# A change to a kernel

A Trainium2 kernel in raw Bass. Each change is traced through the code before it is run; then its result is given, and at the end why.

## The inputs

From the reference program:

~~~python
D_MODEL = 1024
BATCH = 1
SEQ = 256
DEPTH = 2
D_CONV = D_MODEL // 2
D_POOL = D_MODEL // 2
CONV_K = 31
POOL_WINDOWS = (2, 4, 8, 16)
N_POOL_GROUPS = len(POOL_WINDOWS)
POOL_GROUP = D_POOL // N_POOL_GROUPS
POOL_OUT_GROUP = D_MODEL // N_POOL_GROUPS
N_BRANCHES = 2
D_IN = 2 * D_CONV + D_POOL + N_BRANCHES * D_MODEL
N_EXPERT_GROUPS = 4
EXPERTS_PER_GROUP = 8
N_EXPERTS = N_EXPERT_GROUPS * EXPERTS_PER_GROUP
TOP_K = 2
D_EXPERT = D_MODEL // 4
N_MOD = 6
EPS = 1e-6
HEAD_DIM = 64
N_HEADS = D_MODEL // HEAD_DIM
SWA_Q_HEADS = N_HEADS // 2
SWA_KV_HEADS = max(1, SWA_Q_HEADS // 4)
MOBA_HEADS = N_HEADS - SWA_Q_HEADS
SWA_WIDTH = SWA_Q_HEADS * HEAD_DIM
SWA_KV_WIDTH = SWA_KV_HEADS * HEAD_DIM
MOBA_WIDTH = MOBA_HEADS * HEAD_DIM
MIX_WIDTH = SWA_WIDTH + MOBA_WIDTH
IN_COLS = SWA_WIDTH + 2 * SWA_KV_WIDTH + 3 * MOBA_WIDTH
SWA_WINDOW = 128
SWA_BLOCK = 128
MOBA_BLOCK = 256
MOBA_TOPK = 3
MOBA_Q_CHUNK = 128
T5_BUCKETS = 32
T5_MAX_DIST = 128
N_MOD_2 = 9
def setup_inputs(seed=0):
    out = dict(first_inputs(seed))
    for name, value in second_inputs(seed + 1).items():
        if name != "x":
            out[name + "_2"] = value
    return out
def setup_inputs(seed=0):
    import zlib
    import numpy as np
    out = dict(_drawn_inputs(seed))
    spreads = {}
    factors = {'conv_b': 4.547,
     'conv_ln_g': 3.743,
     'conv_ln_b': 7.085,
     'b_conv_out': 5.677,
     'b_router_group': 27.118,
     'b_router_expert': 6.597,
     'mix_b_in_2': 5.396,
     'attn_sinks_2': 4.4,
     'group_gain_2': 7.184,
     'ada_b_2': 2.836}
    for name, (base, spread) in spreads.items():
        noise = np.random.default_rng([zlib.crc32(name.encode()), seed]).standard_normal(out[name].shape)
        drawn = base * np.exp(spread * noise) if base else spread * noise
        out[name] = __import__('jax').numpy.asarray(drawn.astype(out[name].dtype))
    for name, factor in factors.items():
        out[name] = (out[name] * factor).astype(out[name].dtype)
    return out
~~~

## The kernel

This version passes the check below. Parts that the changes do not touch are left out, as marked.

~~~python
import itertools
import math
from contextlib import ExitStack
import numpy as np
import concourse.bass as bass
from concourse import mybir
F32 = mybir.dt.float32
F32R = mybir.dt.float32r
ALU = mybir.AluOpType
ACT = mybir.ActivationFunctionType
X = mybir.AxisListType.X
P = 128
T = 256
D = 1024
KD = D // P
TH = T // P
L = 2
EPS = 1e-6
K_ORDER = [0, 4, 1, 5, 2, 6, 3, 7]
QUARTERS = [(0, 0), (1, 0), (0, 1), (1, 1)]
# ... lines 21 to 31 left out
NH = 16
# ... lines 33 to 37 left out
UNITS_FF = 2816 // 256
RING = 4
BUF = 3 * KD * 256
COLS = 768
AC = COLS // P
ARENA = 10560
WINDOWS_MAX = T // P
SLOTS = GRP * P
AHEAD = 3
WIN_1 = [3, 6, 7, 10, 11]
ADA_1 = [None] * AHEAD + [4, 5, 8, 9, 12]
BRANCH_1, OUT_1 = 14, [15, 18]
AHEAD_1 = [13, 16, 17]
EXPERT_1 = [19 + e for e in range(32)]
UNITS_1 = 48
# ... lines 53 to 60 stand in the diff
SPLITS = 3
PIECES_FF = 6 * UNITS_FF
HIGHS = 4
# ... lines 64 to 72 left out
ROWS_2 = dict(ada=(0, 72), pre=(72, 24), post=(96, 24))
NR_2 = 120
ROWS_3 = dict(q=(0, 4), k=(4, 1), qb=(5, 4), kb=(9, 4), gain=(13, 8))
NR_3 = 21
# ... lines 77 to 89 stand in the diff
        return self[name]
def build(nc, a, out, scratch):
    with ExitStack() as ctx:
# ... lines 93 to 96 left out
        ring = sb("ring", [P, RING, BUF])
# ... lines 98 to 106 left out
        bias = sb("bias", [P, NH, T])
# ... lines 108 to 111 left out
        ones = sb("ones", [P, P])
        eps = sb("eps", [P, 1])
# ... lines 114 to 116 left out
        mod = sb("mod", [P, 72])
        gs = sb("gs", [P, KD])
# ... lines 119 to 126 left out
        before = sb("before", [P, P])
        ahead = sb("ahead", [P, AHEAD * AC])
        cnext = sb("cnext", [P, KD])
# ... lines 130 to 133 left out
        ps = ctx.enter_context(nc.psum_tensor("ps", [P, 8, 512], F32))
        wsp = nc.alloc_sbuf_tensor_at("wsp", [P, SPLITS, 2, PIECE], F32R, offset=arena_at)
        at = arena_at + 4 * SPLITS * 2 * PIECE
        hsp = nc.alloc_sbuf_tensor_at("hsp", [P, 2, KD, T], F32R, offset=at)
# ... lines 138 to 146 left out
        ga, at = carve(0, KD, T)
        gb, at = carve(at, KD, T)
        vpad, at = carve(at, KC, PAD + T)
        cv, at = carve(at, KC, T)
        sg, at = carve(at, KC, T)
        upad, at = carve(at, KC, UPAD + T)
        w1, at = carve(at, KC, UPAD + T)
        w2, at = carve(at, KC, UPAD + T)
        assert at <= ARENA
        hg, at = carve(0, WINDOWS_MAX, KD * SLOTS)
        hg = hg.rearrange("p w (k s) -> p w k s", k=KD)
        yg, at = carve(at, WINDOWS_MAX, D)
        gselT, at = carve(at, WINDOWS_MAX, GRP * T)
        gselT = gselT.rearrange("p w (g t) -> p w g t", g=GRP)
        actT, at = carve(at, 2, WINDOWS_MAX * 2 * P)
# ... lines 162 to 164 left out
        hth = nc.alloc_sbuf_tensor_at("hth", [P, TH, D], F32R, offset=silu_at)
        htl = nc.alloc_sbuf_tensor_at("htl", [P, TH, D], F32R, offset=arena_at + 4 * (ARENA + KD * T))
        gsel_r = nc.alloc_sbuf_tensor_at("gsel_r", [P, WINDOWS_MAX, TH, SLOTS], F32R,
                                         offset=arena_at + 4 * WINDOWS_MAX * KD * SLOTS)
        gsel = gsel_r[:].bitcast(F32)
# ... lines 170 to 180 left out
        xt = x[:].rearrange("p k t -> p (k t)").rearrange("p (h d) -> p h d", h=TH)
        diag = std[:, 0:TH * P].rearrange("p (h n) -> p h n", h=TH)
        ysum, ypart, yroot, yinv = (std[:, 256 + 4 * i:260 + 4 * i] for i in range(4))
        xsum, xpart, xroot, xinv = (std[:, 272 + 4 * i:276 + 4 * i] for i in range(4))
# ... lines 185 to 188 left out
        spread, gate_row = tA_flat[:, 0:D], tA_flat[:, D:2 * D]
        sqs = tA_flat[:, 0:D].rearrange("p (t n) -> p t n", t=4)
        ytok = arena[:, 8192:8192 + TH * D].rearrange("p (h d) -> p h d", h=TH)
        atok = h.rearrange("p k t -> p (k t)").rearrange("p (h d) -> p h d", h=TH)
        junk = nc.alloc_sbuf_tensor_at("junk", [P, TH, 2, 512], F32, offset=silu_at)
        def xT(k):
            return ps[:, 2 + k // 2, k % 2 * T:(k % 2 + 1) * T]
        def yps(hf, dh):
            return ps[:, 4 + 2 * hf + dh, :]
        def wide_cols(dh):
            return slice(512 * dh, 512 * dh + 512)
        qa, at = carve(0, 4, T)
        ka, at = carve(at, 1, T)
        va, at = carve(at, TH, P)
        qb, at = carve(at, 4, T)
        kb, at = carve(at, 4, T)
        vb, at = carve(at, TH, 2 * T)
        yT, at = carve(at, KD, T)
        sc, at = carve(at, 4, 2 * 384)
# ... lines 208 to 218 left out
        S = Named(**{n: s for n, s in zip(NAMES, cleared)})
        act_own, dve_own, pool_own, pe_own = cleared[-4:]
# ... lines 221 to 228 left out
            def wait(self):
                self.eng.wait_ge(self.s, self.n)
# ... lines 231 to 235 left out
        def wait_landed(eng, blk, l, unit, extra=0, parts=(0, 1)):
            for part in parts:
                eng.wait_ge(landed[unit % RING][part], (turn(blk, l, unit) + extra + 1) * (32, 16)[part])
        def release(eng, unit, parts=(0, 1)):
# ... lines 240 to 243 left out
        def units_in(u):
            return u - 1 if u >= AHEAD else 1
        def boundary(eng, own, n, clears=False):
# ... lines 247 to 281 left out
        def split_part(slot, part, n, view=None):
# ... lines 283 to 290 left out
        def _(sp):
# ... lines 292 to 302 left out
            def ada_unit(blk, l, w, u, extra=0, col=None):
                unit = (ADA_1, ADA_2)[blk][u]
                acquire(blk, l, unit, extra)
                ada_columns(unit, w, l, slice(u * COLS, (u + 1) * COLS) if col is None else bass.ds(col, COLS))
# ... lines 307 to 338 left out
            def ffn_unit(l, f, unit, e, extra=0):
                acquire(1, l, unit, extra, (0,))
                for g, w in enumerate((a.ffn_w_gate_2, a.ffn_w_up_2)):
                    send(unit, g, w3(unit)[:, g], w[bass.ds(l, 1), f, :, bass.ds(e * 256, 256)].rearrange(
                        "a (k p) n -> p (a k) n", p=P))
                acquire(1, l, unit, extra, (1,))
                send(unit, 2, wdown(unit), a.ffn_w_down_2[bass.ds(l, 1), f, bass.ds(e * 256, 256), :].rearrange(
                    "a (k p) n -> p (a k) n", p=P))
# ... lines 347 to 440 left out
            for l in range(L):
# ... lines 442 to 448 left out
                def put(dst, src):
                    sp.dma_start(dst, src).then_inc(small[1], 16)
# ... lines 451 to 467 left out
                def next_layer(u):
                    unit = AHEAD_2[u]
                    acquire(1, l, unit)
                    if l < L - 1:
                        ada_columns(unit, a.ada_w_2, l + 1, slice(u * COLS, (u + 1) * COLS))
                    else:
                        sp.sem_inc(landed[unit % RING][0], 32)
# ... lines 475 to 490 stand in the diff
            sp.dma_start(rows[:, 0, :], xt[:, 0, :]).then_inc(fin, 16)
            for dh in range(2):
                sp.wait_ge(S.px, 4 * last_sums + 3 + dh)
                sp.dma_start(rows[:, 1, wide_cols(dh)], xt[:, 1, wide_cols(dh)]).then_inc(fin, 16)
            sp.wait_ge(fin, 16 * 3)
        @block.tensor
        def _(pe):
# ... lines 498 to 510 left out
            def ada_sum(n, slot, bank, col=0):
                pe.wait_ge(S.ada_acc, n + 1)
                for c in range(AC):
                    last = mm(ps[:, bank, col + c:col + c + 1], acc[:, slot, c * P:(c + 1) * P], ones[:, 0:1],
                              start=True, stop=True)
                last.then_inc(S.ada_sum, 1)
# ... lines 517 to 522 left out
            def thrice(dst, slot, n, w, v_hi, v_lo, start, stop):
                hi, lo = (w(split_part(slot, part, n)) for part in range(2))
# ... lines 525 to 527 left out
            def gate_up(at, count, ready=None):
                for q in range(4):
                    pe.wait_ge(S.wlo, count + q + 1)
                    for k in (2 * q, 2 * q + 1):
                        if ready is not None:
                            pe.wait_ge(S.hl, ready + k + 1)
                        for c in range(2):
                            for g in range(2):
                                last = thrice(ps[:, c, g * T:(g + 1) * T], (at + q) % SPLITS, q,
                                              lambda w: w[:, g, k % 2, c * P:(c + 1) * P],
                                              hsp[:, 0, k, :], hsp[:, 1, k, :],
                                              start=(k == 0 and g == 0), stop=(k == KD - 1))
                    last.then_inc(S.wused, 1)
# ... lines 541 to 567 left out
                def up(e, j0, j1):
                    unit = EXPERT_1[e]
                    if j0 == 0:
                        if nw == 2:
                            wait_landed(pe, 0, l, unit, parts=(0,))
                        need = e - 1 if nw == 1 else e
                        if need > 0:
                            pe.wait_ge(S.act, need)
                    g = e // EPG
                    for j in range(j0, j1):
                        n = up_piece(e, j)
                        if nw == 1:
                            pe.wait_ge(S.wlo, n + 1)
                        for k in (2 * j, 2 * j + 1):
                            if nw == 1:
                                hi, lo = (hsg[:, part, k, g * P:(g + 1) * P] for part in range(2))
                                w_hi = high_piece(n % HIGHS, j)[:, :, k % 2, :]
                                w_lo = low_piece(unit, j)[:, :, k % 2, :]
                                dst = ps[:, e % 2, :]
                                mm(dst, hi, w_hi, start=(k == 0), stop=False)
                                mm(dst, lo, w_hi, start=False, stop=False)
                                last = mm(dst, hi, w_lo, start=False, stop=(k == KD - 1))
                            else:
                                for w in range(nw):
                                    last = mm(ps[:, w, :], hg[:, w, k, g * P:(g + 1) * P], w3(unit)[:, 0:2, k, :],
                                              start=(k == 0), stop=(k == KD - 1))
                        last.then_inc(S.wused, 1)
# ... lines 595 to 682 left out
            with pe.Fori(0, L) as l:
# ... lines 684 to 796 left out
                def gather(nw):
                    for w in range(nw):
# ... lines 799 to 806 left out
                        for k in range(KD):
# ... lines 808 to 814 left out
                            for part, src in enumerate((hth, htl)):
                                dst = ps[:, 2 * (k % 2) + part if nw == 1 else k % 4, :]
# ... lines 817 to 849 left out
            for hf in range(TH):
                for k in range(KD):
                    last = pe.transpose(yps(hf, k // 4)[:, k % 4 * P:(k % 4 + 1) * P], x[:, k, hf * P:(hf + 1) * P],
                                        ident[:])
                    if k % 4 == 3:
                        last.then_inc(S.yq, 1)
            pe.wait_ge(rows_in, (L + 1) * (16 * ROW_LOADS))
            vectors(NR_2, NR_3, bank=1)
            def keep_warm():
                for _ in range(WARM):
                    mm(ps[:, 0, 0:P], ones[:], ident[:], start=True, stop=True)
            def turn_x(j):
                for hf in range(TH):
                    pe.wait_ge(S.dx, TH * j + hf + 1)
                    for k in range(KD):
                        last = mm(xT(k)[:, hf * P:(hf + 1) * P], xt[:, hf, k * P:(k + 1) * P], diag[:, hf, :],
# ... lines 866 to 877 stand in the diff
                    F, j0, gate = 2 * l + f, 3 * l + 2 * f, 3 * l + 2 * f
                    base, pb, more = UNITS_FF * F, PIECES_FF * F, f and l < L - 1
                    def dn(e, at, count, done, first=False, final=False):
                        pe.wait_ge(S.act, done)
                        down(at, count, (base + e) % 2, first, final)
                    keep_warm()
# ... lines 884 to 916 stand in the diff
                    if f:
                        continue
                    keep_warm()
                    turn_x(j0 + 1)
                    pe.wait_ge(S.ada_mod, units_in(10) + MODS * l)
                    def evicted(s, n):
                        pe.wait_ge(s, n)
                    def pair(bank, unit, g, c0):
# ... lines 925 to 943 left out
                    project(ps[:, 2, 0:T], lambda k: w3(m0)[:, 2, k, 0:P], hk)
                    for hf in range(TH):
# ... lines 946 to 953 stand in the diff
                        if i < SWA:
                            r = HD * (i // 4)
# ... lines 956 to 971 left out
                    def turn_pair(t):
                        pe.wait_ge(A.p, t + 1)
                        if t == 0:
                            pe.wait_ge(S.ada_mod, units_in(11) + MODS * l)
# ... lines 976 to 1081 left out
        def _(eng):
# ... lines 1083 to 1185 left out
            with eng.Fori(0, L) as l:
# ... lines 1187 to 1200 left out
                for i in range(6, 14):
                    eng.wait_ge(S.proj, i + 1)
                    gate, j = (ga, i - 6) if i < 10 else (gb, i - 10)
# ... lines 1204 to 1216 left out
                for c in range(KC):
                    eng.wait_ge(S.lnz, c + 1)
                    act_(cv[:, c, :], cv[:, c, :], ACT.Silu, bias=row(vA, ROWS_1, "ln_b", c),
                         scale=row(vA, ROWS_1, "ln_g", c)).then_inc(S.lns, 1)
# ... lines 1221 to 1232 left out
                for hf in range(TH):
                    act_(hth[:, hf, :], htok[:, hf, :], ACT.Identity).then_inc(S.hth, 1)
# ... lines 1235 to 1246 left out
                with eng.Else():
                    experts(l, 1, early=True)
                    second_exp()
                    gather(1)
# ... lines 1251 to 1289 stand in the diff
                    F, j0, gate = 2 * l + f, 3 * l + 2 * f, 3 * l + 2 * f
                    base, pb, units = UNITS_FF * F, PIECES_FF * F, (FFN_2A, FFN_2B)[f]
                    step = 2 - f
# ... lines 1293 to 1308 stand in the diff
                    hi(5, 1, 1)
                    gate_silu(base % 2, pb + 4)
                    hi(6, 1, 2)
                    high_act(base % 2, base + 1)
# ... lines 1313 to 1315 left out
                    gate_silu((base + 1) % 2, pb + 8)
# ... lines 1317 to 1320 left out
                    with eng.Fori(0, 2) as i:
                        for j in range(4):
# ... lines 1323 to 1325 left out
                            gate_silu((base + j) % 2, i * 24 + pb + 14 + 6 * j)
                            hi(16 + 6 * j, 3 + j, 0, i)
                            high_act((base + j) % 2, i * 4 + base + 3 + j, i * 24 + pb + 10 + 6 * j)
# ... lines 1329 to 1344 stand in the diff
                    table(ACT.Exp)
                    eng.wait_ge(S.ada_mod, units_in(6) + MODS * l)
                    eng.wait_ge(S.xT, 3 * (j0 + 1) + 2)
                    for k in range(4):
                        act_(h[:, k, :], xT(k), ACT.Identity, scale=gs[:, k:k + 1],
                             bias=mod[:, 24 + k:25 + k]).then_inc(A.ha, 1)
                    def evict(n):
                        dst, c0, bank, name = ((qa, 0, 0, "q"), (qa, 2, 1, "q"), (ka, 0, 2, "k"), (qb, 0, 3, "qb"),
                                               (kb, 0, 0, "kb"), (qb, 2, 1, "qb"), (kb, 2, 3, "kb"))[n]
                        eng.wait_ge(A.mm, n + 1)
                        for c in range(1 if name == "k" else 2):
                            last = act_(dst[:, c0 + c, :], ps[:, bank, c * T:(c + 1) * T], ACT.Identity,
                                        bias=row(vB, ROWS_3, name, c0 + c))
                        last.then_inc(A.qk, 1)
                    def softmax(i):
                        st = stat[:, i % 4, :]
                        eng.wait_ge(A.nm, i + 1)
                        for n, cols in enumerate((slice(0, T), slice(T, 384))):
                            for a in range(2):
                                at = 2 * n + a
                                last = act_(sc[:, i % 4, a, cols], sc[:, i % 4, a, cols], ACT.Exp,
                                            bias=st[:, 4 + at:5 + at], accum_out=st[:, 8 + at:9 + at])
# ... lines 1367 to 1369 left out
                    def result(t):
# ... lines 1371 to 1373 left out
                        act_(sqs[:, t % 4, :], ps[:, VALUE_BANK, 0:T], ACT.Square).then_inc(A.sqv, 1)
                        act_(yT[:, t, :], ps[:, VALUE_BANK, 0:T], ACT.Identity,
                             scale=row(vB, ROWS_3, "gain", t)).then_inc(A.y, 1)
                    def keep_local(q):
                        hf, dh = QUARTERS[q]
                        eng.wait_ge(A.mm, 10 + q)
# ... lines 1380 to 1387 stand in the diff
                    evict(4)
                    softmax(1)
# ... lines 1390 to 1403 left out
                    table(ACT.Sqrt)
# ... lines 1405 to 1407 left out
                    keep_local(2)
                    result(7)
# ... lines 1410 to 1416 stand in the diff
            own = Own(eng, dve_own)
            def ada_unit(blk, l, unit, n, slot, cond, extra=0, k0=0, k1=KD):
                w = wada(unit)
                if k0 == 0:
                    wait_landed(eng, blk, l, unit, extra)
                    if isinstance(n, int) and n >= 2:
                        eng.wait_ge(S.ada_sum, n - 1)
                for k in range(k0, k1):
                    if k == 0:
                        last = v_.tensor_scalar(acc[:, slot, :], w[:, 0, :], cond[:, 0:1], None, ALU.mult)
                    else:
                        eng.wait_ge(S.ada_part, n * (KD - 1) + k)
                        last = v_.scalar_tensor_tensor(acc[:, slot, :], w[:, k, :], cond[:, k:k + 1],
                                                       acc[:, slot, :], ALU.mult, ALU.add)
                    last.then_inc(S.ada_part if k < KD - 1 else S.ada_acc, 1)
                if k1 == KD:
                    eng.wait_ge(S.ada_acc, n + 1)
                    release(eng, unit)
            def ada_mod(u, bias_at, bank, sums_before=0):
                eng.wait_ge(S.ada_sum, u - AHEAD + 1 + sums_before)
                v_.tensor_tensor(mod[:, bass.ds(u * AC, AC)], ps[:, bank, 0:AC], vA[:, bass.ds(u * AC + bias_at, AC)],
                                 ALU.add).then_inc(S.ada_mod, 1)
# ... lines 1439 to 1447 stand in the diff
            def gains(scale_at, gain):
                own(v_.scalar_tensor_tensor(gs[:], mod[:, scale_at:scale_at + KD], 1.0, gain, ALU.add, ALU.mult))
            def normalize(n):
                own.wait()
                eng.wait_ge(S.rstd, n + 1)
                for k in range(KD):
                    v_.scalar_tensor_tensor(h[:, k, :], x[:, k, :], gs[:, k:k + 1], rstd[:, 0:T], ALU.mult, ALU.mult
                                            ).then_inc(S.hn, 1)
            def low(at, count, unit, n):
                eng.wait_ge(S.whi, count + 1)
                v_.tensor_tensor(split_part(at % SPLITS, 1, n), piece(unit, n), split_part(at % SPLITS, 0, n, F32),
                                 ALU.subtract).then_inc(S.wlo, 1)
                if n in (3, 5):
                    eng.wait_ge(S.wlo, count + 1)
                    release(eng, unit, (n // 4,))
            def product(slot, count):
                eng.wait_ge(S.sil, count)
                v_.tensor_tensor(silu[:, slot, :, :], silu[:, slot, :, :], ps[:, 0:2, T:2 * T], ALU.mult
                                 ).then_inc(S.prod, 1)
            def low_act(slot, count):
                eng.wait_ge(S.ph, count)
# ... lines 1469 to 1731 left out
            def gate_spread(gate_at, factor, gain_at):
                own.link(v_.scalar_tensor_tensor(gpost, mod[:, gate_at:gate_at + KD], factor,
                                                 vA[:, gain_at:gain_at + KD], ALU.mult, ALU.mult))
                v_.tensor_tensor(spread.rearrange("p (k q) -> p k q", k=KD),
                                 ident[:].unsqueeze(1).to_broadcast([P, KD, P]),
                                 gpost.unsqueeze(2).to_broadcast([P, KD, P]), ALU.mult).then_inc(S.dg, 1)
            def scale_x(j, hf):
                eng.wait_ge(S.xsd, TH * j + hf + 1)
                own.link(v_.reciprocal(xinv[:, hf:hf + 1], xroot[:, hf:hf + 1]))
                v_.tensor_scalar(diag[:, hf, :], ident[:], xinv[:, hf:hf + 1], None, ALU.mult).then_inc(S.dx, 1)
# ... lines 1742 to 1764 stand in the diff
            eng.wait_ge(S.ada_mod, units_in(2))
            gains(8, vA[:, 72:80])
            eng.wait_ge(first_in, 16 * 8)
            eng.wait_ge(S.yq, 4)
            for hf in range(TH):
                invert_y(0, hf)
                for dh in range(2):
                    v_.scalar_tensor_tensor(xt[:, hf, wide_cols(dh)], yps(hf, dh), yinv[:, hf:hf + 1],
                                            fin_row[:, wide_cols(dh)], ALU.mult, ALU.mult).then_inc(S.px, 1)
            for hf in range(TH):
                scale_x(0, hf)
            for l in range(L):
# ... lines 1777 to 1779 left out
                for f in range(2):
                    F, j0 = 2 * l + f, 3 * l + 2 * f
                    base, pb, units, more = UNITS_FF * F, PIECES_FF * F, (FFN_2A, FFN_2B)[f], f and l < L - 1
                    def lo(at, e, n, i=None):
                        low(at, pb + at if i is None else i * 24 + pb + at, units[e], n)
                    def ada_now(k0, k1, j=0, i=None):
                        if f == 0:
                            n, extra = (j, 0) if i is None else (i * 4 + j, i * 2)
                            ada_unit(1, l, ADA_2[AHEAD + j], n + 12 * l, j % 2, c2, extra, k0, k1)
# ... lines 1789 to 1802 stand in the diff
                                         ALU.mult, ALU.add).then_inc(S.hn, 1)
                    def low_tokens(k):
# ... lines 1805 to 1838 stand in the diff
                            ada_now(0, 2, j, i)
                            lo(13 + 6 * j, 2 + j, 3, i)
                            ada_now(2, 5, j, i)
# ... lines 1842 to 1864 stand in the diff
                        gains(8, vA[:, 72:80])
                    elif f == 0:
                        ada_unit(1, l, ADA_2[11], 8 + 12 * l, 0, c2, 0, 0, 5)
# ... lines 1868 to 1875 stand in the diff
                    for k in range(4, KD):
                        v_.tensor_scalar(h[:, k, :], xT(k), gs[:, k:k + 1], mod[:, 24 + k:25 + k],
                                         ALU.mult, ALU.add).then_inc(A.hv, 1)
                    gate_spread(40, 1.0, 104)
                    ada_unit(1, l, ADA_2[11], 8 + 12 * l, 0, c2, 0, 5, KD)
# ... lines 1881 to 1888 left out
                    def add_values(hf):
                        eng.wait_ge(A.mm, 8 + hf)
                        v_.tensor_tensor(vb[:, hf, :], ps[:, hf, :], vbias[:, P:], ALU.add).then_inc(A.vv, 1)
                    def front(i):
# ... lines 1893 to 1898 left out
                        v_.scalar_tensor_tensor(sc[:, i % 4, :, T:384], ps[:, 4:6, T:384], HD ** -0.5,
                                                bias[:, 2 * i:2 * i + 2, P:T], ALU.mult, ALU.add).then_inc(A.sc, 1)
# ... lines 1901 to 1911 left out
                    def sums(t):
# ... lines 1913 to 1942 left out
                    if l < L - 1:
                        ada_unit(1, l, AHEAD_2[0], 9, 1, cnext, 0, 0, 3)
                    else:
                        wait_landed(eng, 1, l, AHEAD_2[0])
                        release(eng, AHEAD_2[0])
                    eng.wait_ge(A.gsd, 1)
                    own.link(v_.reciprocal(ginv, groot))
                    for q, (hf, dh) in enumerate(QUARTERS):
# ... lines 1951 to 1958 stand in the diff
                        hf, dh = QUARTERS[q]
                        eng.wait_ge(S.yq, 4 * (j0 + 2) + q + 1)
                        if q in (1, 3):
                            for unit in (OUT_2[0:1], OUT_2[1:3])[dh]:
                                release(eng, unit)
                        v_.scalar_tensor_tensor(atok[:, hf, wide_cols(dh)], yps(hf, dh), ginv[:, 2 + hf:3 + hf],
# ... lines 1965 to 1979 stand in the diff
            own = Own(eng, pool_own)
            tmp = act[:].rearrange("p a b t -> p (a b t)")[:, 0:P]
            own(g_.memset(ident[:], 0.0))
            own(g_.memset(tmp, 0.0))
            own.wait()
            g_.affine_select(out=ident[:], in_=ident[:], compare_op=ALU.not_equal, fill=1.0, base=0,
# ... lines 1986 to 1997 left out
            with eng.Fori(0, L) as l:
# ... lines 1999 to 2003 left out
                src = upad
                for s in range(KC):
                    dst = (w1, w2)[s % 2]
# ... lines 2007 to 2009 left out
                    src = dst
# ... lines 2011 to 2073 left out
~~~

## The check

Each version is built for the chip and then run in the instruction-level simulator with its race detector on. The run must end, and the outputs must be finite and agree with the reference within bounds. A version can fail by a data race, a semaphore race, a deadlock, NaN or inf, wrong values, a read of memory that it has not written, or a refusal by the build. The simulator fills memory that was never written with NaN and refuses most reads of bytes that still belong to an earlier tile.

## Change 1, to the kernel above

~~~diff
--- before.py
+++ after.py
@@ -53,8 +53,8 @@
 ADA_2 = [None] * AHEAD + [5 + 2 * i for i in range(9)]
 FFN_2A = [3, 4] + [6 + 2 * i for i in range(9)]
 MIX_2, OUT_2 = [23, 24, 25], [26, 27, 28]
-AHEAD_2 = [29, 31, 32]
-FFN_2B = [30] + [33 + e for e in range(10)]
+AHEAD_2 = [29, 31, 41]
+FFN_2B = [30] + [32 + e for e in range(9)] + [42]
 UNITS_2 = 40
 assert UNITS_1 % RING == 0 and UNITS_2 % RING == 0
 PIECE = 1024
@@ -77,13 +77,13 @@
 LOW_BY_ACT = 5
 PAIRS = NH // 2
 VALUE_BANK = 2
-MODS = 11
+MODS = 12
 WARM = 12
 ROW_LOADS = 9
 SMALL_1, SMALL_2 = 4, 5
 NAMES = ("vec_t vec ada_acc ada_sum ada_mod sq sum std rstd hn h proj ev v conv ln1 lnc lnq ln2 lnd lnr lnz lns "
          "upad pooled yb_t yb ya_t ya mix o_t xm log_t log ada_part lexp pad ht_t ht sel rank route gath_t gath "
-         "gt_t gt cs_t cs gathl whi wlo wused prod ph hl atl sil act at_t at yg sc_t xs xe gsel hth htl yq sd px xsd dx xT dg rep gr").split()
+         "gt_t gt cs_t cs gathl whi wlo wused prod ph hl atl sil act at_t at yg sc_t xs xe gsel hth htl yq ysq sd px xsd dx xT dg rep gr").split()
 ATTENTION = "mm qk vv S sc nm e p T pt pv y inv ha hv sqv ssum gsd oev yc".split()
 class Named(dict):
     def __getattr__(self, name):
@@ -475,16 +475,16 @@
                         sp.sem_inc(landed[unit % RING][1], 16)
                 next_layer(0)
                 ffn_unit(l, 1, FFN_2B[0], 0)
-                for u in range(1, AHEAD):
-                    next_layer(u)
+                next_layer(1)
                 if l < L - 1:
                     sp.wait_ge(rows_read, L + l + 1)
                     rows_2(l + 1)
                 with sp.Fori(0, 2) as i:
                     for j in range(4):
                         ffn_unit(l, 1, FFN_2B[1 + j], i * 4 + 1 + j, i)
-                for e in range(9, UNITS_FF):
-                    ffn_unit(l, 1, FFN_2B[e], e)
+                ffn_unit(l, 1, FFN_2B[9], 9)
+                next_layer(2)
+                ffn_unit(l, 1, FFN_2B[10], 10)
             rows = out[0].rearrange("(h p) d -> p h d", p=P)
             last_sums = 3 * L
             sp.wait_ge(S.px, 4 * last_sums + 2)
@@ -866,12 +866,11 @@
                                   start=True, stop=True)
                         if k == KD - 1 or (hf and k == 3):
                             last.then_inc(S.xT, 1)
-            def spread_gate(n, part, bank=2):
-                if part == 0:
-                    pe.wait_ge(S.dg, n + 1)
-                elif bank == 2:
-                    pe.wait_ge(S.gr, 2 * n + 1)
-                mm(ps[:, bank, :], ones[:], spread[:, wide_cols(part)], start=True, stop=True).then_inc(S.rep, 1)
+            def spread_gate(n, bank):
+                pe.wait_ge(S.dg, n + 1)
+                for part in range(2):
+                    mm(ps[:, bank + part, :], ones[:], spread[:, wide_cols(part)], start=True, stop=True
+                       ).then_inc(S.rep, 1)
             for l in range(L):
                 A = attention[l]
                 for f in range(2):
@@ -884,33 +883,34 @@
                     turn_x(j0)
                     if F:
                         pe.wait_ge(S.prod, base)
-                    gate_up(0, pb, KD * F)
+                    up = gate_up
+                    up(0, pb, KD * F)
+                    pe.wait_ge(S.prod, base + 1)
+                    up(4, pb + 4)
                     if more:
-                        ada_sum(9, 1, 3, 0)
-                    pe.wait_ge(S.prod, base + 1)
-                    gate_up(4, pb + 4)
+                        ada_sum(9, 1, 4)
+                        pe.wait_ge(S.ada_mod, units_in(11) + 1)
                     dn(0, 8, pb + 8, base + 1, first=True)
                     with pe.Fori(0, 2) as i:
                         for j in range(4):
                             pe.wait_ge(S.prod, i * 4 + base + j + 2)
-                            gate_up(10 + 6 * j, i * 24 + pb + 10 + 6 * j)
+                            up(10 + 6 * j, i * 24 + pb + 10 + 6 * j)
                             dn(1 + j, 14 + 6 * j, i * 24 + pb + 14 + 6 * j, i * 4 + base + j + 2)
                             if f == 0:
                                 pe.wait_ge(S.ada_mod, i * 4 + j + units_in(2) + MODS * l)
                                 ada_sum(i * 4 + j + 12 * l, j % 2, 3)
+                    pe.wait_ge(S.prod, base + 10)
+                    up(58, pb + 58)
+                    dn(9, 62, pb + 62, base + 10)
+                    pe.wait_ge(S.prod, base + 11)
                     spread_gate(gate, 0)
-                    pe.wait_ge(S.prod, base + 10)
-                    gate_up(58, pb + 58)
                     if more:
                         ada_sum(10, 0, 3, AC)
                         ada_sum(11, 1, 3, 2 * AC)
-                    spread_gate(gate, 1)
-                    dn(9, 62, pb + 62, base + 10)
-                    if more:
-                        pe.wait_ge(S.gr, 2 * gate + 2)
                         pe.wait_ge(rows_in, (L + l + 2) * (16 * ROW_LOADS))
                         vectors(NR_2, NR_3, bank=2, n=2)
                     dn(10, 64, pb + 64, base + 11, final=True)
+                    pe.wait_ge(S.gr, 2 * gate + 2)
                     if F < 2 * L - 1:
                         pe.wait_ge(S.yq, 4 * (j0 + 2))
                         pe.sem_inc(S.wused, 1)
@@ -946,8 +946,7 @@
                         last = project(ps[:, 2, T + hf * P:T + (hf + 1) * P],
                                        lambda k: h[:, k, hf * P:(hf + 1) * P], lambda k: w3(m0)[:, 2, k, P:2 * P])
                     last.then_inc(A.mm, 1)
-                    spread_gate(gate + 1, 0, 6)
-                    spread_gate(gate + 1, 1, 7)
+                    spread_gate(gate + 1, 6)
                     pe.wait_ge(A.mm, 3)
                     release(pe, m0)
                     def head(i):
@@ -1251,39 +1250,44 @@
                     experts(l, 1)
                 assert own.n == after_moe
                 boundary(eng, own, l + 1)
-            def root_of(src, ready, sums, part, root, done):
+            def root_y(j, src, ready):
                 def one(hf):
                     for dh in range(2):
+                        at = 2 * hf + dh
                         ready(hf, dh)
-                        at = 2 * hf + dh
-                        own(act_(junk[:, hf, dh, :], src(hf, dh), ACT.Square, accum_out=sums[:, at:at + 1]))
-                        own.wait()
+                        act_(junk[:, hf, dh, :], src(hf, dh), ACT.Square, accum_out=ysum[:, at:at + 1]
+                             ).then_inc(S.ysq, 1)
+                        eng.wait_ge(S.ysq, 4 * j + at + 1)
                         if dh == 0:
-                            own(act_(part[:, hf:hf + 1], sums[:, at:at + 1], ACT.Identity, bias=eps[:, 0:1],
+                            own(act_(ypart[:, hf:hf + 1], ysum[:, at:at + 1], ACT.Identity, bias=eps[:, 0:1],
                                      scale=1.0 / D))
                     own.wait()
-                    act_(root[:, hf:hf + 1], sums[:, at:at + 1], ACT.Sqrt, bias=part[:, hf:hf + 1], scale=1.0 / D
-                         ).then_inc(done, 1)
+                    act_(yroot[:, hf:hf + 1], ysum[:, at:at + 1], ACT.Sqrt, bias=ypart[:, hf:hf + 1], scale=1.0 / D
+                         ).then_inc(S.sd, 1)
                 return one
-            def root_y(j):
-                return root_of(yps, lambda hf, dh: eng.wait_ge(S.yq, 4 * j + 2 * hf + dh + 1),
-                               ysum, ypart, yroot, S.sd)
-            def root_attention(A):
-                def ready(hf, dh):
-                    eng.wait_ge(A.yc, (1, 3, 3, 4)[2 * hf + dh])
-                return root_of(lambda hf, dh: atok[:, hf, wide_cols(dh)], ready, ysum, ypart, yroot, S.sd)
+            def root_down(j):
+                return root_y(j, yps, lambda hf, dh: eng.wait_ge(S.yq, 4 * j + 2 * hf + dh + 1))
+            def root_attention(j, A):
+                return root_y(j, lambda hf, dh: atok[:, hf, wide_cols(dh)],
+                              lambda hf, dh: eng.wait_ge(A.yc, (1, 3, 3, 4)[2 * hf + dh]))
             def root_x(j):
-                return root_of(lambda hf, dh: xt[:, hf, wide_cols(dh)],
-                               lambda hf, dh: eng.wait_ge(S.px, 4 * j + 2 * hf + dh + 1),
-                               xsum, xpart, xroot, S.xsd)
+                def one(hf):
+                    eng.wait_ge(S.px, 4 * j + 2 * hf + 2)
+                    own(act_(junk[:, hf, :, :], xt[:, hf, :].rearrange("p (d n) -> p d n", d=2), ACT.Square,
+                             accum_out=xsum[:, hf:hf + 1]))
+                    own.wait()
+                    act_(xroot[:, hf:hf + 1], xsum[:, hf:hf + 1], ACT.Sqrt, bias=eps[:, 0:1], scale=1.0 / D
+                         ).then_inc(S.xsd, 1)
+                return one
             def both(one):
                 for hf in range(TH):
                     one(hf)
-            def keep_gate(n, part, bank=2):
-                eng.wait_ge(S.rep, 2 * n + part + 1)
-                act_(gate_row[:, wide_cols(part)], ps[:, bank, :], ACT.Identity).then_inc(S.gr, 1)
+            def keep_gate(n, bank):
+                for part in range(2):
+                    eng.wait_ge(S.rep, 2 * n + part + 1)
+                    act_(gate_row[:, wide_cols(part)], ps[:, bank + part, :], ACT.Identity).then_inc(S.gr, 1)
             table(ACT.Sqrt)
-            both(root_y(0))
+            both(root_down(0))
             for l in range(L):
                 A = attention[l]
                 for f in range(2):
@@ -1293,16 +1297,22 @@
                     def hi(at, e, n, i=None):
                         count, extra = (pb + at, 0) if i is None else (i * 24 + pb + at, i * step)
                         high(at, count, l, units[e], n, extra)
-                    def tokens(k0, k1):
-                        for k in range(k0, k1):
-                            eng.wait_ge(S.hn, KD * F + k + 1)
+                    def tokens(half):
+                        eng.wait_ge(S.xT, 3 * j0 + 2 + half)
+                        for k in (4 * half, 4 * half + 1):
+                            at = 48 * f + k
+                            for dst in (h[:, k, :], hsp[:, 0, k, :]):
+                                last = act_(dst, xT(k), ACT.Identity, scale=gs[:, k:k + 1], bias=mod[:, at:at + 1])
+                            last.then_inc(S.h, 1)
+                        for k in (4 * half + 2, 4 * half + 3):
+                            eng.wait_ge(S.hn, 4 * F + k - 2 * half - 1)
                             act_(hsp[:, 0, k, :], h[:, k, :], ACT.Identity).then_inc(S.h, 1)
                     hi(0, 0, 0)
                     both(root_x(j0))
                     table(ACT.Silu)
-                    tokens(0, 3)
+                    tokens(0)
                     hi(1, 0, 1)
-                    tokens(3, KD)
+                    tokens(1)
                     hi(2, 0, 2)
                     hi(3, 0, 3)
                     hi(4, 1, 0)
@@ -1329,16 +1339,15 @@
                             hi(17 + 6 * j, 3 + j, 1, i)
                             hi(18 + 6 * j, 3 + j, 2, i)
                     hi(61, 10, 3)
-                    keep_gate(gate, 0)
                     hi(62, 9, 4)
                     hi(63, 9, 5)
                     gate_silu((base + 10) % 2, pb + 62)
-                    keep_gate(gate, 1)
                     hi(64, 10, 4)
                     high_act((base + 10) % 2, base + 11, pb + 58)
                     hi(65, 10, 5)
                     table(ACT.Sqrt)
-                    both(root_y(j0 + 1))
+                    keep_gate(gate, 0)
+                    both(root_down(j0 + 1))
                     if f:
                         continue
                     both(root_x(j0 + 1))
@@ -1380,8 +1389,7 @@
                         act_(atok[:, hf, wide_cols(dh)], ps[:, q % 2, :], ACT.Identity).then_inc(A.oev, 1)
                     for n in range(3):
                         evict(n)
-                    keep_gate(gate + 1, 0, 6)
-                    keep_gate(gate + 1, 1, 7)
+                    keep_gate(gate + 1, 6)
                     evict(3)
                     eng.wait_ge(small[1], (l + 1) * (16 * SMALL_2))
                     softmax(0)
@@ -1410,7 +1418,7 @@
                     keep_local(3)
                     eng.wait_ge(A.ssum, 2)
                     act_(groot, ps[:, 3, 0:4], ACT.Sqrt, bias=eps[:, 0:1], scale=1.0 / DC).then_inc(A.gsd, 1)
-                    both(root_attention(A))
+                    both(root_attention(j0 + 2, A))
         @block.vector
         def _(eng):
             v_ = nc.vector
@@ -1439,9 +1447,9 @@
             def mod_ahead(bias_at):
                 n = AHEAD * AC
                 v_.tensor_tensor(mod[:, 0:n], ahead[:], vA[:, bias_at:bias_at + n], ALU.add).then_inc(S.ada_mod, 1)
-            def keep_ahead(n, bank):
+            def keep_ahead(n, bank, c0=0, c1=AHEAD * AC):
                 eng.wait_ge(S.ada_sum, n)
-                v_.tensor_copy(ahead[:], ps[:, bank, 0:AHEAD * AC]).then_inc(S.ada_mod, 1)
+                v_.tensor_copy(ahead[:, c0:c1], ps[:, bank, c0:c1]).then_inc(S.ada_mod, 1)
             def invert(n):
                 eng.wait_ge(S.std, n + 1)
                 v_.reciprocal(rstd[:, 0:T], std[:, 0:T]).then_inc(S.rstd, 1)
@@ -1742,23 +1750,17 @@
             def invert_y(j, hf):
                 eng.wait_ge(S.sd, TH * j + hf + 1)
                 own.link(v_.reciprocal(yinv[:, hf:hf + 1], yroot[:, hf:hf + 1]))
-            def post(j, hf, src, dst):
+            def gated(hf, dh, src):
+                own(v_.tensor_tensor(ytok[:, hf, wide_cols(dh)], src(hf, dh), gate_row[:, wide_cols(dh)], ALU.mult))
+            def gated_down(j, hf):
+                for dh in range(2):
+                    eng.wait_ge(S.ysq, 4 * j + 2 * hf + dh + 1)
+                    gated(hf, dh, yps)
+            def add_row(j, hf):
                 invert_y(j, hf)
                 for dh in range(2):
-                    own(v_.scalar_tensor_tensor(dst[:, hf, wide_cols(dh)], src(hf, dh), yinv[:, hf:hf + 1],
-                                                gate_row[:, wide_cols(dh)], ALU.mult, ALU.mult))
-            def add(hf, src, dh, n):
-                eng.wait_ge(dve_own, n)
-                v_.tensor_tensor(xt[:, hf, wide_cols(dh)], xt[:, hf, wide_cols(dh)], src[:, hf, wide_cols(dh)],
-                                 ALU.add).then_inc(S.px, 1)
-            def add_row(j, hf, src, scale=True):
-                n = own.n
-                add(hf, src, 0, n - 1)
-                if hf and scale:
-                    scale_x(j, 0)
-                add(hf, src, 1, n)
-                if hf and scale:
-                    scale_x(j, 1)
+                    v_.scalar_tensor_tensor(xt[:, hf, wide_cols(dh)], ytok[:, hf, wide_cols(dh)], yinv[:, hf:hf + 1],
+                                            xt[:, hf, wide_cols(dh)], ALU.mult, ALU.add).then_inc(S.px, 1)
             c2 = cvec[:, KD:2 * KD]
             copy_vectors(NR_2, NR_3, bank=1)
             mod_ahead(0)
@@ -1789,14 +1791,14 @@
                     def ada_next(u, k0, k1):
                         if more:
                             ada_unit(1, l, AHEAD_2[u], 9 + u, (9 + u) % 2, cnext, 0, k0, k1)
-                        elif f and k1 == KD:
+                        elif f and k1 == KD and u:
                             wait_landed(eng, 1, l, AHEAD_2[u])
                             release(eng, AHEAD_2[u])
                     def tokens(k):
-                        if k == 0:
+                        if k == 2:
                             own.wait()
                             eng.wait_ge(S.xT, 3 * j0 + 2)
-                        elif k == 4:
+                        elif k == 6:
                             eng.wait_ge(S.xT, 3 * j0 + 3)
                         at = 48 * f + k
                         v_.tensor_scalar(h[:, k, :], xT(k), gs[:, k:k + 1], mod[:, at:at + 1],
@@ -1805,34 +1807,45 @@
                         eng.wait_ge(S.h, KD * F + k + 1)
                         v_.tensor_tensor(hsp[:, 1, k, :], h[:, k, :], hsp[:, 0, k, :].bitcast(F32), ALU.subtract
                                          ).then_inc(S.hl, 1)
+                    def gate_and_up(e, more=0):
+                        product((base + e) % 2, more + base + e + 1)
+                    def gate_times_up(e, more=0):
+                        pass
                     lo(0, 0, 0)
-                    tokens(0)
-                    tokens(1)
-                    for k in range(2, KD):
-                        low_tokens(k - 2)
-                        if k == 5:
-                            lo(1, 0, 1)
-                        tokens(k)
-                    low_tokens(KD - 2)
-                    low_tokens(KD - 1)
+                    tokens(2)
+                    tokens(3)
+                    for k in range(4):
+                        low_tokens(k)
+                    lo(1, 0, 1)
+                    tokens(6)
+                    tokens(7)
+                    for k in range(4, KD):
+                        low_tokens(k)
                     lo(2, 0, 2)
                     lo(3, 0, 3)
                     lo(4, 1, 0)
                     lo(5, 1, 1)
-                    product(base % 2, base + 1)
+                    ada_next(0, 3, 5)
+                    gate_and_up(0)
                     lo(6, 1, 2)
+                    gate_times_up(0)
                     low_act(base % 2, base + 1)
+                    ada_next(0, 5, KD)
                     lo(7, 1, 3)
-                    ada_next(1, 0, 4)
+                    ada_next(1, 0, 2)
                     lo(8, 0, 4)
-                    ada_next(1, 4, KD)
+                    if more:
+                        keep_ahead(10, 4, 0, AC)
+                    ada_next(1, 2, 5)
                     lo(9, 0, 5)
-                    product((base + 1) % 2, base + 2)
+                    gate_and_up(1)
                     lo(10, 2, 0)
+                    gate_times_up(1)
                     low_act((base + 1) % 2, base + 2)
-                    ada_next(2, 0, 4)
+                    ada_next(1, 5, KD)
                     lo(11, 2, 1)
-                    ada_next(2, 4, KD)
+                    if f:
+                        gate_spread(64, 0.5, 112)
                     lo(12, 2, 2)
                     with eng.Fori(0, 2) as i:
                         for j in range(4):
@@ -1842,23 +1855,30 @@
                             lo(14 + 6 * j, 1 + j, 4, i)
                             ada_now(5, KD, j, i)
                             lo(15 + 6 * j, 1 + j, 5, i)
-                            product((base + j) % 2, i * 4 + base + 3 + j)
+                            gate_and_up(2 + j, i * 4)
                             lo(16 + 6 * j, 3 + j, 0, i)
+                            gate_times_up(2 + j, i * 4)
                             low_act((base + j) % 2, i * 4 + base + 3 + j)
                             lo(17 + 6 * j, 3 + j, 1, i)
                             lo(18 + 6 * j, 3 + j, 2, i)
                             if f == 0:
                                 mod2(i * 4 + AHEAD + j)
-                    gate_spread(16 + 48 * f, 0.5, 96 + 16 * f)
+                    if f == 0:
+                        gate_spread(16, 0.5, 96)
+                    ada_next(2, 0, 3)
                     lo(61, 10, 3)
+                    ada_next(2, 3, 5)
                     lo(62, 9, 4)
+                    ada_next(2, 5, 7)
                     lo(63, 9, 5)
-                    product((base + 10) % 2, base + 11)
+                    ada_next(2, 7, KD)
+                    gate_and_up(10)
                     lo(64, 10, 4)
+                    gate_times_up(10)
                     low_act((base + 10) % 2, base + 11)
                     lo(65, 10, 5)
                     if more:
-                        keep_ahead(12, 3)
+                        keep_ahead(12, 3, AC, AHEAD * AC)
                         copy_vectors(NR_2, NR_3, bank=2, n=2)
                         mod_ahead(0)
                         eng.wait_ge(S.ada_mod, MODS + units_in(2))
@@ -1868,8 +1888,10 @@
                         gains(32, vA[:, 80:88])
                     eng.wait_ge(S.gr, 2 * j0 + 2)
                     for hf in range(TH):
-                        post(j0 + 1, hf, yps, ytok)
-                        add_row(j0 + 1, hf, ytok, F < 2 * L - 1)
+                        gated_down(j0 + 1, hf)
+                        add_row(j0 + 1, hf)
+                    for hf in range(TH if F < 2 * L - 1 else 0):
+                        scale_x(j0 + 1, hf)
                     if f:
                         continue
                     eng.wait_ge(S.xT, 3 * (j0 + 1) + 3)
@@ -1951,8 +1973,6 @@
                         eng.wait_ge(A.oev, q + 1)
                         own(v_.tensor_scalar(atok[:, hf, wide_cols(dh)], atok[:, hf, wide_cols(dh)],
                                              ginv[:, hf:hf + 1], None, ALU.mult))
-                    if l < L - 1:
-                        ada_unit(1, l, AHEAD_2[0], 9, 1, cnext, 0, 3, KD)
                     gains(56, vA[:, 88:96])
                     own.wait()
                     def both_groups(q):
@@ -1965,15 +1985,15 @@
                                                 atok[:, hf, wide_cols(dh)], ALU.mult, ALU.add).then_inc(A.yc, 1)
                     def mine(hf, dh):
                         return atok[:, hf, wide_cols(dh)]
-                    for q in range(3):
+                    eng.wait_ge(S.gr, 2 * j0 + 4)
+                    for q, (hf, dh) in enumerate(QUARTERS):
                         both_groups(q)
-                    eng.wait_ge(S.gr, 2 * j0 + 4)
-                    post(j0 + 2, 0, mine, atok)
-                    both_groups(3)
-                    add_row(j0 + 2, 0, atok)
-                    eng.wait_ge(A.yc, 4)
-                    post(j0 + 2, 1, mine, atok)
-                    add_row(j0 + 2, 1, atok)
+                        eng.wait_ge(A.yc, q + 1)
+                        gated(hf, dh, mine)
+                        if q >= 2:
+                            add_row(j0 + 2, hf)
+                    for hf in range(TH):
+                        scale_x(j0 + 2, hf)
         @block.gpsimd
         def _(eng):
             g_ = nc.gpsimd
~~~

### Trace

1. The hunks in order.
 - Constants: `AHEAD_2 = [29, 31, 41]`, `FFN_2B = [30] + [32..40] + [42]` (ring slots are unit % 4).
 - `MODS` 12; a new semaphore `ysq`.
 - SP: `next_layer(2)` moves between feed-forward units 9 and 10.
 - PE `spread_gate` does both halves, in banks 0/1 or 6/7. `ada_sum(9)` goes to bank 4, with a wait on `ada_mod`; 10 and 11 stay in bank 3.
 - ACT: `root_y` signals `ysq`, `root_x` squares a whole row, `keep_gate` does both halves. `tokens(half)` makes h for k = 0, 1, 4, 5.
 - DVE: `keep_ahead` takes columns. `gated` writes `ytok`, and `add_row` fuses scale and add. Tokens are k = 2, 3, 6, 7. `ada_next` pieces move, `gate_spread(64)` is earlier, and the attention tail is reordered.

2. Unit order on SP. The second half issues 29, 30, 31, then the loop `ffn_unit(l, 1, FFN_2B[1 + j], i * 4 + 1 + j, i)`. At i=0 this is units 32, 33, 34, 35. At i=1 the same slots go one turn on, which is 36 to 39. Then come 40 (e=9), 41 (ahead) and 42 (e=10). The sequence is dense and ends at 42, so SP agrees with the tables.

3. Do the readers' loops name the same units? ACT has `high(at, count, l, units[e], n, extra)` with extra `i * step`, and step is 1 for f=1. One turn is four units.
 - i=0, j=0: `hi(16, 3, 0, 0)` uses `FFN_2B[3]` = 34, right for e=3.
 - i=1, j=0: 34 + 4 = 38, and `FFN_2B[7]` = 38, right.
 - i=1, j=2: `FFN_2B[5]` = 36, plus 4 is 40, and `FFN_2B[9]` = 40, right.
 - i=1, j=3: piece 16 + 18 + 24 = 58, with e = 6 + 4 = 10. `FFN_2B[6]` = 37, plus 4 is 41. But `FFN_2B[10]` = 42.
 Pieces 58, 59 and 60, from `hi(16 + 6 * j, ...)`, `hi(17 + 6 * j, ...)` and `hi(18 + 6 * j, ...)`, are thus addressed in slot 37 % 4 = 1 with the turn of unit 41. The weights of e=10 land in slot 42 % 4 = 2. `lo` uses the same `units[e]`, so DVE takes slot 1 too.
 The old table gave 38 + 4 = 42, which matched. For f=0, `FFN_2A[6]` = 14, plus two turns is 22 = `FFN_2A[10]`, which still matches.

4. What does slot 1 hold then? At l=0 it holds unit 41, the modulation weights of the next layer. At l=1 `next_layer` only increments the semaphores, so unit 37's old weights remain. Both are finite, and neither is the first four-piece part of e=10. `up(58, pb + 58)` multiplies k = 0 to 5 by them. The values are wrong on every schedule.

5. Is there a deadlock? Unit 41 needs slot 1 free. Unit 37 is e=6, whose low piece 5 is at i=1, j=1 in DVE's loop, before j=3. Unit 41 can land, and the turn that ACT names is reached. Nothing hangs there. Unit 42 needs unit 38 (e=7), released at i=1, j=2. That closes also.

6. What orders ACT's read of slot 2 at `hi(61, 10, 3)`? This call names unit 42 and n=3, the last piece of part 0. The body of `high` is left out. The printed waits on `landed` come through `wait_landed(eng, blk, l, unit, extra, parts)`. `up` takes it only at `if j0 == 0`, and `low` releases at `if n in (3, 5)` with part `n // 4`.
 If `high` waits once per part, at n=0 and n=4, the n=0 call for e=10 waited on `landed[1][0]` instead of `landed[2][0]`. Then nothing before `hi(61, 10, 3)` observes the arrival of unit 42's part 0. DVE's `ada_next(2, ...)` waits for unit 41 only, and PE's waits in `up` and `dn` are on split pieces. The DMA write of slot 2 and the ACT read would be unordered.
 The Trainium skill's DMA page says only the full semaphore count shows that data has landed, so the arrival of unit 41 vouches for nothing in unit 42. If `high` waits at every piece, this read is safe and only step 4 remains.

7. Modulation counts. `units_in(11)` = 10: one `mod_ahead` and nine `ada_mod`. At l=0, `keep_ahead(10, 4, 0, AC)` makes 11, the second makes 12 and `mod_ahead` makes 13. The wait `MODS + units_in(2)` is 12 + 1 = 13. PE's `units_in(11) + 1` = 11 is met before `dn(0, ...)` overwrites bank 4. Correct.

8. Partial sums. Unit n=9 uses slot 1 and is split 0:3, 3:5, 5:8. Unit 10 is split 0:2, 2:5, 5:8. Unit 11 is split 0:3, 3:5, 5:7, 7:8. The `ada_part` thresholds follow k. Unit 11 waits for `ada_sum` >= 10, so slot 1 is free of unit 9. At l=1, `ada_next(0, ...)` is rightly excluded by `and u`, since attention already released unit 29.

9. Tokens. ACT waits for hn `4 * F + k - 2 * half - 1`: k=2 gives 1, 3 gives 2, 6 gives 3, 7 gives 4, which is DVE's order. ACT reads banks 2 and 4, while DVE reads 3 and 5. At `xT` 3*j0+2 PE may still write k=4 to 7, in banks 4 and 5, while banks 2 and 3 are read. ACT's k=4, 5 wait for 3*j0+3. No collision.

10. The tail. `gated_down` waits for `ysq`, so DVE reads a yps bank after ACT has squared it. `add_row` takes `sd` and writes `xt` after `own.link`. `ytok` occupies arena floats 8192 to 10239, over `hsp` (6144 to 10239). It is written after the final down sums arrive, and the next `hsp` write waits for `xT`, which follows `scale_x` and `px`. In attention the overlap is with `sc[2:4]`, whose last use precedes the values behind `oev` and `yq`. Banks 0/1 for `spread_gate(gate, 0)` follow `prod` base+11, so the last product has been read. The early `gate_spread(64)` overwrites `spread` after the previous gate's `gr` wait.

11. Weighing. The certain fault is that expert slice 10 of the second feed-forward reads unit 41's slot for pieces 58 to 60, giving finite wrong values seen at the end. From the same mistaken index, `hi(61, 10, 3)` loses the wait that covered unit 42's part 0, provided `high` waits once per part. The race detector would report that in layer 0, before any output is compared. The form of `low` and `up` favours the once-per-part reading, which stays an inference. The forecast is a data race between the DMA of unit 42 and ACT's read, with wrong values as the alternative.

Verdict before the run: it fails with a data race (chance of passing: 3 in 100).

### Result

The version failed with a data race.

~~~text
RaceCondition: Single-core race (core 0)
READ(ring) without proper synchronization with prior op WRITE(ring) that updates landed2 to 1104, but this READ only waited on landed2 >= 1088. The prior op is SDMA packets on HWDGE queue of SP (qSPDynamicHW) engines 0,1,2,3,4,5,6,7,8,9,10,11,12,13,14,15 (#472 on engine 0).
Prior Instruction I-831 :  SP DMACopy wait:S[free2]>=35 out=[dt.float32@ring_set+12288:[[24576, 128], [256, 8], [1, 256]]] in=[dt.float32@in_ffn_w_gate_2_dram_set+2886144:[[2816, 128], [360448, 8], [1, 256]]] queue=qSPDynamicHW mode=Copy oob_is_err=True cce_op=AluOpType.bypass single_packet=False ant_dge_precooked=True  update:S[landed2]+=16
Current Instruction I-11711 : ACT Activation wait:S[wused]>=125 out=[dt.float32r@wsp_49_set+2048:[[6144, 128], [1, 1024]]] in=[dt.float32@ring_set+13824:[[24576, 128], [2048, 2], [1, 512]], 0, 1, 0] func=ActivationFunctionType.Identity  update:S[whi]++1
~~~

## Trying a fix

Steps 3 and 6 found this fault. The write at `ring` 12288 is unit 42 in slot 2; the read at 13824 is `hi(61, 10, 3)`, whose wait 1088 predates 1104. Slice 10 must be unit 41, as the loops compute; the ahead unit takes 42, also on SP.

~~~diff
--- before.py
+++ after.py
@@ -54,6 +54,6 @@
 FFN_2A = [3, 4] + [6 + 2 * i for i in range(9)]
 MIX_2, OUT_2 = [23, 24, 25], [26, 27, 28]
-AHEAD_2 = [29, 31, 41]
-FFN_2B = [30] + [32 + e for e in range(9)] + [42]
+AHEAD_2 = [29, 31, 42]
+FFN_2B = [30] + [32 + e for e in range(10)]
 UNITS_2 = 40
 assert UNITS_1 % RING == 0 and UNITS_2 % RING == 0
@@ -484,6 +484,6 @@
                         ffn_unit(l, 1, FFN_2B[1 + j], i * 4 + 1 + j, i)
                 ffn_unit(l, 1, FFN_2B[9], 9)
+                ffn_unit(l, 1, FFN_2B[10], 10)
                 next_layer(2)
-                ffn_unit(l, 1, FFN_2B[10], 10)
             rows = out[0].rearrange("(h p) d -> p h d", p=P)
             last_sums = 3 * L
~~~

`FFN_2B[6]` plus one turn is now 41, equal to `FFN_2B[10]`, so pieces 58 to 61 share one slot and turn. SP still issues 29 to 42 densely. Unit 42 needs unit 38, released at i=1, j=2, before `ada_next(2, 0, 3)` waits for it, so no cycle appears. What remains is a second fault hidden behind the race, chiefly `ytok` over left-out arena tiles in the attention tail. Chance of passing: 83 in 100.

The patched version passed the check.

SP's sequence was dense before the patch too. The pass confirms that making slice 10 unit 41, one turn after `FFN_2B[6]`, ends the race and that the outputs agree; the patched version was not run on a chip. The patch cures the fault: the loops and the table now name one unit for slice 10. It gives up the place of `next_layer(2)` between the last two slices, so that load is issued after slice 10. Taking pieces 58 to 60 out of both readers' loops and addressing them by `FFN_2B[10]` would also make the units agree, but no run tried it. No run tested the other hunks alone.

## Why change 1 failed

The rule comes from the code: inside the loop a slice's ring position is a base entry plus `i * step` turns of four units, so in the second half each entry that the readers' loops start from, 1 to 6, must lie exactly one turn before the entry four slices later. Before the change the entry for the last slice kept that distance from `units[6]`, and so the arrival wait made for its first piece covered the later pieces of the same part.

A chip would be harmed: pieces 58 to 60 take wrong bytes on every schedule, and the Trainium skill's DMA page takes only the full semaphore count as proof that data has landed.

The trace in hindsight. The forecast of a data race was right. Step 3 decided it, and step 6 carried it to the very read in the message.

Step 6 rested on the left-out body of `high`. The result bears out its once-per-part reading: the reported instruction itself waits only on `wused`, and no earlier wait covered the arrival.

The wrong values of steps 3 and 4 come from the same index. The message does not show them, because the race was reported first. The patched version does not have them, since its table and its loops agree.

To carry over. When a table of ring units is renumbered and loops address it as a base entry plus whole turns, compute base plus turns for every entry that each reader reaches and compare it with the table's own entry, because a gap in the table can move both the slot read and the arrival wait that later pieces rely on.
